# A change to a kernel

A Trainium2 kernel in raw Bass. Each change is traced through the code before it is run; then its result is given, and at the end why.

## The inputs

From the reference program:

~~~python
D_MODEL = 1024
BATCH = 1
SEQ = 1024
DEPTH = 2
GRID_W = 64
CTX_LEN = 256
N_MIXERS = 3
EPS = 1e-6
N_MOD = 6
N_HEADS = 16
HEAD_DIM = D_MODEL // N_HEADS
N_KV_HEADS = 4
Q_GROUP = N_HEADS // N_KV_HEADS
Q_BLOCK = 128
ROPE_THETA = 10000.0
POOL_WINDOWS = (2, 4, 8, 16)
N_POOL_GROUPS = len(POOL_WINDOWS)
POOL_GROUP_DIM = D_MODEL // N_POOL_GROUPS
SGU_CHUNK = 128
SGU_WIDTH = D_MODEL
SGU_GROUPS = 8
SGU_GROUP_DIM = SGU_WIDTH // SGU_GROUPS
FFN_HIDDEN = 2816
CONV_WIDTH = 3
kernel_name = "hybrid_interleaved_diffusion_trunk"
_drawn_inputs = setup_inputs
def setup_inputs(seed: int = 0) -> dict:
    key = jax.random.key(seed)
    ks = iter(jax.random.split(key, 32))
    D, F = D_MODEL, FFN_HIDDEN
    n_a = len(range(0, DEPTH, N_MIXERS))
    n_b = len(range(1, DEPTH, N_MIXERS))
    n_c = len(range(2, DEPTH, N_MIXERS))
    nrm = lambda shape, s: jax.random.normal(next(ks), shape, jnp.float32) * s
    gain = lambda shape: 1.0 + nrm(shape, 0.02)
    qkv_w = (N_HEADS + 2 * N_KV_HEADS) * HEAD_DIM
    return {
        "x": nrm((BATCH, SEQ, D), 1.0),
        "c": nrm((BATCH, D), 1.0),
        "ctx": nrm((BATCH, CTX_LEN, D), 1.0),
        "c_ctx": nrm((D,), 1.0),
        "ada_w": nrm((DEPTH, D, N_MOD * D), 0.5 * D ** -0.5),
        "ada_b": nrm((DEPTH, N_MOD * D), 0.02),
        "norm_w": gain((DEPTH, 2, D)),
        "attn_wqkv": nrm((n_a, D, qkv_w), D ** -0.5),
        "attn_q_gain": gain((n_a, HEAD_DIM)),
        "attn_k_gain": gain((n_a, HEAD_DIM)),
        "attn_wo": nrm((n_a, N_HEADS * HEAD_DIM, D), (N_HEADS * HEAD_DIM) ** -0.5),
        "pool_w": nrm((n_b, N_POOL_GROUPS, POOL_GROUP_DIM, POOL_GROUP_DIM), POOL_GROUP_DIM ** -0.5),
        "pool_b": nrm((n_b, D), 0.02),
        "pool_scale": 1.0 + nrm((n_b, D), 0.1),
        "sgu_w_in": nrm((n_c, D, 2 * SGU_WIDTH), D ** -0.5),
        "sgu_v_gain": gain((n_c, SGU_WIDTH)),
        "sgu_w_s": nrm((n_c, SGU_GROUPS, SGU_CHUNK, SGU_CHUNK), SGU_CHUNK ** -0.5),
        "sgu_b_s": 1.0 + nrm((n_c, SGU_GROUPS, SGU_CHUNK), 0.1),
        "sgu_w_out": nrm((n_c, SGU_WIDTH, D), SGU_WIDTH ** -0.5),
        "ffn_w_up": nrm((DEPTH, D, 2 * F), D ** -0.5),
        "ffn_conv_w": nrm((DEPTH, CONV_WIDTH, 2 * F), CONV_WIDTH ** -0.5),
        "ffn_conv_b": nrm((DEPTH, 2 * F), 0.02),
        "ffn_w_down": nrm((DEPTH, F, D), F ** -0.5),
        "final_norm": gain((D,)),
    }
def setup_inputs(seed=0):
    import zlib
    import numpy as np
    out = dict(_drawn_inputs(seed))
    spreads = {}
    factors = {'ctx': 8.0,
     'c_ctx': 2.861,
     'norm_w': 5.513,
     'attn_q_gain': 8.0,
     'attn_k_gain': 8.0,
     'pool_b': 64.0,
     'ffn_conv_b': 6.916,
     'final_norm': 8.16}
    for name, (base, spread) in spreads.items():
        noise = np.random.default_rng([zlib.crc32(name.encode()), seed]).standard_normal(out[name].shape)
        drawn = base * np.exp(spread * noise) if base else spread * noise
        out[name] = __import__('jax').numpy.asarray(drawn.astype(out[name].dtype))
    for name, factor in factors.items():
        out[name] = (out[name] * factor).astype(out[name].dtype)
    return out
~~~

## The kernel

This version passes the check below. Parts that the changes do not touch are left out, as marked.

~~~python
import concourse.bass as bass
from concourse import mybir
from contextlib import ExitStack
def hybrid_trunk(nc, x, c, ctx, c_ctx, ada_w, ada_b, norm_w, wqkv, q_gain, k_gain, wo,
                 pool_w, pool_b, pool_scale, w_up, conv_w, conv_b, w_down, final_norm,
                 rope_cos, rope_sin, pool_edge, out):
    fp32 = mybir.dt.float32
    fp32r = mybir.dt.float32r
    ALU = mybir.AluOpType
    ACT = mybir.ActivationFunctionType
    AX = mybir.AxisListType
    P = 128
    NT, D = x.shape[1], x.shape[2]
    NC = ctx.shape[1]
    TT, CT, FT = NT // P, NC // P, D // P
    KT = TT + CT
    NK = KT * P
    HD = q_gain.shape[1]
# ... lines 19 to 21 left out
    HALF = 512
    FH = w_down.shape[1]
    HT = FH // P
    NI = HT // 2
    UC = 256
    MT = 6 * FT
    NU = 6 * D // UC
# ... lines 29 to 33 left out
    U_K, U_V, U_Q, U_WO = 0, 1, 2, 6
    NQU = NH * HD // UC
    NWO = D // UC
    U_F0 = U_WO + NWO
    U_POOL = U_F0 + 3 * NI
    U_F1 = U_POOL + 1
    KB = 1024
    base = (nc.sbuf_base + 63) // 64 * 64
    es = ExitStack()
    with es:
        def at(name, shape, off, dt=fp32):
            return nc.alloc_sbuf_tensor_at(name, shape, dt, offset=base + int(off))
        def sem(name):
            return es.enter_context(nc.semaphore(name))
# ... lines 48 to 50 left out
        qa = [at(f"qa{i}", [P, NT], 4 * KB * i, fp32r) for i in range(2)]
        qb = [at(f"qb{i}", [P, NT], (8 + 4 * i) * KB, fp32r) for i in range(2)]
        ka = [at(f"ka{i}", [P, NK], (16 + 5 * i) * KB, fp32r) for i in range(2)]
        kb = [at(f"kb{i}", [P, NK], (26 + 5 * i) * KB, fp32r) for i in range(2)]
# ... lines 55 to 89 left out
        SQ = [sq_a, sq_y, sq_b, sq_y]
        S_BANK = [4, 0, 4, 0]
        o_sb = [at(f"o_sb{i}", [P, D], (4 * i) * KB) for i in range(4)]
        fn_bc = at("fn_bc", [P, D], 201 * KB)
        tabs = [at(f"tab{i}", [P, TT, HD], (191 + 2 * i) * KB) for i in range(4)]
        p32 = [at(f"p32_{i}", [P, 2 * HALF], (191 + 4 * i) * KB) for i in range(2)]
        acc = [at(f"acc{i}", [P, UC], (199 + i) * KB) for i in range(2)]
        id_r = at("id_r", [P, P], 199 * KB, fp32r)
        s1 = at("s1", [P, HALF], 201 * KB)
        s2 = at("s2", [P, HALF], 203 * KB)
# ... lines 100 to 114 left out
        ident = small("ident", P)
        one = small("one", 1)
        eps = small("eps", 1)
# ... lines 118 to 125 left out
        std = small("std", KT)
        rstd = small("rstd", KT)
        mx = [at(f"mx{i}", [P, 3 * TT], 199.5 * KB + 96 * i) for i in range(2)]
        mxr = at("mxr", [P, TT], 199.5 * KB + 192)
        mneg = [at(f"mneg{i}", [P, TT], 199.5 * KB + 224 + 32 * i, fp32r) for i in range(2)]
# ... lines 131 to 134 left out
        ps = es.enter_context(nc.psum_tensor("ps", [P, 8, HALF], fp32))
        def wide(b, n=2):
            return ps[:, b:b + n, :].rearrange("p a b -> p (a b)")
        rows_in = sem("rows_in"); c_in = sem("c_in"); gain_in = sem("gain_in"); rope_in = sem("rope_in")
        x_in = [sem("x_in0"), sem("x_in1")]; ctx_in = sem("ctx_in"); conv1_in = sem("conv1_in")
        edge_in = sem("edge_in"); xre_in = [sem("xre_in0"), sem("xre_in1")]; out_done = [sem(f"out_done{i}") for i in range(4)]; fn_in = sem("fn_in")
        ada_in = [sem("ada_in0"), sem("ada_in1")]; adae_in = [sem(f"adae_in{u}") for u in range(8)]
        raw_in = [sem(f"raw_in{i}") for i in range(3)]
        hi_step = sem("hi_step")
        unit_here = sem("unit_here")
        w_split = sem("w_split")
        id_ready = sem("id_ready"); cst_init = sem("cst_init"); rows_t = sem("rows_t"); cst_ready = sem("cst_ready")
        csil_ready = sem("csil_ready"); vstep = sem("vstep"); astep = sem("astep")
        acc_dve = sem("acc_dve"); acc_pool = sem("acc_pool"); pstep = sem("pstep")
        ada_sum = sem("ada_sum"); adac_sum = sem("adac_sum"); adaf_sum = sem("adaf_sum"); adaf_out = sem("adaf_out"); mod_ready = sem("mod_ready")
        x_sq = sem("x_sq"); x_rstd = sem("x_rstd"); x_scaled = sem("x_scaled")
        xt_ready = sem("xt_ready"); t_ready = sem("t_ready"); h_split = sem("h_split")
        blk = sem("blk"); kq_out = sem("kq_out"); ssq_ready = sem("ssq_ready"); kq_std = sem("kq_std")
        roped = sem("roped"); v_hi_ready = sem("v_hi_ready"); v_out = sem("v_out"); tab_ready = sem("tab_ready")
# ... lines 154 to 159 stand in the diff
        oT_ps = sem("oT_ps"); oT_hi = sem("oT_hi"); oT_lo = sem("oT_lo")
        xr_ps = sem("xr_ps"); xr_out = sem("xr_out"); wo_ps = sem("wo_ps"); wo_out = sem("wo_out")
        sq_ready = sem("sq_ready"); sq_added = sem("sq_added"); sq_used = sem("sq_used"); ss_std = sem("ss_std"); ss_rstd = sem("ss_rstd")
        bc_ready = sem("bc_ready"); nt_ready = sem("nt_ready"); n_hi = sem("n_hi"); n_lo = sem("n_lo"); n_lo_p = sem("n_lo_p")
        up_ps = sem("up_ps"); y_ready = sem("y_ready"); cv_half = sem("cv_half"); cv_done = sem("cv_done")
        silu_ready = sem("silu_ready"); g_ready = sem("g_ready"); g_hi_ready = sem("g_hi_ready"); g_lo_ready = sem("g_lo_ready")
        dn_ps = sem("dn_ps"); dn_out = sem("dn_out")
        hp_ready = sem("hp_ready"); pooled = sem("pooled"); pooled_p = sem("pooled_p"); pmstep = sem("pmstep"); nl_step = sem("nl_step"); pmdstep = sem("pmdstep")
        pad_ready = sem("pad_ready"); pl_ps = sem("pl_ps"); pl_t = sem("pl_t"); pl_out = sem("pl_out")
        fin_ps = sem("fin_ps"); fin_out = sem("fin_out")
        NP_ = TT // 2
        BLKS = [(U_K, p) for p in range(NP_ + 1)] + [(U_V, p) for p in range(NP_ + 1)] \
            + [(U_Q + u, p) for u in range(NQU) for p in range(NP_)]
        KQ = [b for b, (u, _) in enumerate(BLKS) if u != U_V]
        VB = [b for b, (u, _) in enumerate(BLKS) if u == U_V]
        EARLY = 2 * D // UC
        NQA = D // UC * 2
        U_WA = EARLY + NQA
        U_FA = 2 * NU - 2 * (NI - 1)
        NWA = U_FA - U_WA
# ... lines 180 to 190 stand in the diff
        def acc_at(u):
            if u < U_WA:
                return acc[u % 2], (u - 2 if u >= EARLY + 2 else None)
            k = u - U_WA
            return acc_w[k % 6], (u - 6 if k >= 6 else None)
        SLOT = [u % 2 for u in range(U_F0)] + ([0, 1] + [0, 2, 1] * (NI - 1) + [2]) + [1] + ([0, 1] + [0, 2, 1] * (NI - 1) + [2])
        NUNITS = len(SLOT)
# ... lines 198 to 202 left out
        def unit_src(u):
# ... lines 204 to 207 left out
            if u < U_WO:
                return cols_of(wqkv[0], (u - U_Q) * UC)
            if u < U_F0:
                return cols_of(wo[0], (u - U_WO) * UC)
            if u == U_POOL:
                return pool_w[0].rearrange("g (t p) e -> p (g t) e", p=P)
        def used(u):
            if u < U_WO:
                return blk, max(b for b, (v, _) in enumerate(BLKS) if v == u) + 1
            if u < U_F0:
                return wo_ps, 4 * (u - U_WO + 1)
            if u == U_POOL:
                return pl_ps, 2 * FT
            l, v = (0, u - U_F0) if u < U_POOL else (1, u - U_F1)
            if v == 3 * NI - 1:
                return dn_ps, 2 * FT * NI * (l + 1)
            i, kind = (0, 2 * v) if v < 2 else ((v + 1) // 3, (v + 1) % 3)
            assert kind != 1
            return up_ps, 4 * NI * l + 4 * i + kind + 2
# ... lines 227 to 233 stand in the diff
            return raw[s][:, :].rearrange("p (t n) -> p t n", n=UC)
        def hl(s):
            return (w_hi[s][:, :].rearrange("p (t n) -> p t n", n=UC),
                    w_lo[s][:, :].rearrange("p (t n) -> p t n", n=UC))
        def hl_down(s):
            return (w_hi[s][:, :].rearrange("p (t n) -> p t n", n=D),
                    w_lo[s][:, :].rearrange("p (t n) -> p t n", n=D))
# ... lines 241 to 244 left out
        NM = 3 * TT
# ... lines 246 to 258 left out
        FB = [U_F0, U_F1]
        block = es.enter_context(nc.Block())
        def mix_tiles(e, win, hp, f0, step, done, lo_done, between=()):
            n = [0]
            def link(ins):
                n[0] += 1
                ins.then_inc(step, 1)
                e.wait_ge(step, n[0])
# ... lines 267 to 274 left out
            for i in range(HF):
# ... lines 276 to 288 left out
                for lev in range(g + 1):
# ... lines 290 to 295 left out
                    link(e.tensor_tensor(win[d][:, at0[d] - m:at0[d] + NT + m], s_[:, so - lo_:so - lo_ + NT + 2 * m],
# ... lines 297 to 315 left out
        def _(sp):
            def ada(u):
                l, v = divmod(u, NU)
                if u < EARLY:
                    sp.dma_start(ada_e[u][:, :, :], ada_w[l][:, v * UC:(v + 1) * UC].rearrange("(p t) n -> p t n", t=FT)
                                 ).then_inc(adae_in[u], 16)
                    return
                if u == EARLY + 1:
                    sp.wait_ge(acc_dve, NE)
                    sp.wait_ge(acc_pool, NE)
                if u >= EARLY + 2:
                    sp.wait_ge(*acc_of(u - 2))
                sp.dma_start(ada_raw[u % 2][:, :, :],
                             ada_w[l][:, v * UC:(v + 1) * UC].rearrange("(p t) n -> p t n", t=FT)
                             ).then_inc(ada_in[u % 2], 16)
            def load(u):
                n_, prev = nth(u)
                if prev is not None:
                    sp.wait_ge(w_split, prev + 1)
# ... lines 335 to 356 left out
            def load_up(l, s, col, n_wait):
                if n_wait is not None:
                    sp.wait_ge(w_split, n_wait)
                sp.dma_start(raw3(s), w_up[l][:, bass.ds(col, UC)].rearrange("(t p) n -> p t n", p=P)
                             ).then_inc(raw_in[s], 16)
            def load_down(l, row, n_wait, n_ada=None):
                sp.wait_ge(w_split, n_wait)
# ... lines 364 to 377 left out
            sp.wait_ge(acc_dve, NE + len(DVE_ADA))
            sp.wait_ge(acc_pool, NPA)
            for l in range(2):
                b = FB[l]
                if l == 1:
                    sp.wait_ge(w_split, nth(U_POOL)[1] + 1)
# ... lines 384 to 386 left out
                with sp.Fori(1, NI) as i:
                    load_up(l, 0, i * UC, i * 3 + (b - 2))
                    load_down(l, (i - 1) * UC, i * 3 + (b - 2), i * 2 + (NPA - 2) if l == 0 else None)
                    if l == 0:
                        sp.wait_ge(w_split, i * 3 + (b + 1))
# ... lines 392 to 396 left out
            for t in range(TT):
                sp.wait_ge(fin_out, t + 1)
                sp.dma_start(out[0, t * P:(t + 1) * P, :], o_sb[t % 4][:, :]).then_inc(out_done[t % 4], 16)
            for o in out_done:
                sp.wait_ge(o, 16 * TT // 4)
        @block.gpsimd
        def _(pool):
# ... lines 404 to 409 left out
            def split_unit(s, n_raw, last, k):
# ... lines 411 to 414 left out
                split(w_hi[s][:, :], w_lo[s][:, :], raw[s][:, :], w_split, k)
            pool.memset(ident[:, :], 0.0).then_inc(id_ready, 1)
            pool.wait_ge(id_ready, 1)
            pool.affine_select(out=ident[:, :], in_=ident[:, :], compare_op=ALU.not_equal, fill=1.0,
                               base=0, pattern=[[-1, P]], channel_multiplier=1).then_inc(id_ready, 1)
            def weigh(w, c0, dst, link, inc):
# ... lines 421 to 423 left out
                while n > 1:
                    link(pool.tensor_tensor(w[:, 0:n, :], w[:, 0:n, :], w[:, n:2 * n, :], ALU.add))
                    n //= 2
                return pool.tensor_tensor(dst[:, :], w[:, 0, :], w[:, 1, :], ALU.add)
            def ada(u):
                if u == 1:
                    pool.wait_ge(csil_ready, 1)
                if u >= EARLY:
                    pool.wait_ge(ada_in[u % 2], 16 * ((u - EARLY) // 2 + 1))
                    if acc_at(u)[1] is not None:
                        pool.wait_ge(ada_sum, acc_at(u)[1] + 1)
                else:
                    pool.wait_ge(adae_in[u], 16)
                    pool.wait_ge(acc_dve, u // 2 + 1)
                def inc(ins, t):
                    chain[0] += 1
                    ins.then_inc(pstep, 1)
                    if t == FT - 1:
                        pool.wait_ge(pstep, chain[0])
                weigh(ada_e[u] if u < EARLY else ada_raw[u % 2], FT if u < EARLY else 0,
                      acc_c[u // 2] if u < EARLY else acc_at(u)[0], lambda ins: inc(ins, FT - 1), inc).then_inc(acc_pool, 1)
            def split_next(u):
                n_, prev = nth(u)
                if u == 1:
                    pool.wait_ge(mod_ready, 2)
                split_unit(SLOT[u], 16 * n_, None if prev is None else used(prev), u)
            ada(1)
            split_next(0)
            for u in range(3, EARLY, 2):
                ada(u)
            split_next(1)
            for u in range(EARLY, U_WA, 2):
                ada(u)
                if u in SPLIT_AT:
# ... lines 458 to 463 stand in the diff
                    pool.wait_ge(pv_step, s - 2)
                pool.tensor_scalar(p_hi[s % 3][:, :], p32[s % 2][:, :], 1.0, 1.0, ALU.mult, ALU.mult
                                   ).then_inc(phi_ready, 1)
                pool.wait_ge(phi_ready, s + 1)
                pool.tensor_tensor(p_lo[s % 3][:, LC:], p32[s % 2][:, LC:], p_hi[s % 3][:, LC:].bitcast(fp32),
                                   ALU.subtract).then_inc(plo2_ready, 1)
            for u in [v for v in POOL_ADA if v >= U_WA]:
# ... lines 471 to 477 stand in the diff
                    pool.wait_ge(adaf_out, i)
                pool.sem_inc(unit_here, 1)
                base_ = chain[0]
                m = [0]
                def inc(ins, t):
                    m[0] += 1
                    ins.then_inc(pstep, 1)
                    if t == FT - 1:
                        pool.wait_ge(pstep, i * (2 * PER_UNIT) + ((z - 2) * PER_UNIT + m[0] + base_))
                weigh(raw3(2), 0, acc_f[z], lambda ins: inc(ins, FT - 1), inc).then_inc(acc_pool, 1)
# ... lines 488 to 497 left out
            for l in range(2):
                b = FB[l]
                if l == 1:
                    split_next(U_POOL)
                    split_next(U_F1)
                    mix_tiles(pool, win_p, hp_p, 0, pmstep, pooled_p, n_lo_p)
                    split_next(U_F1 + 1)
# ... lines 505 to 516 left out
        def _(act):
# ... lines 518 to 529 left out
            for hf in range(2):
                act.dma_start(x_tok[:, hf * TT // 2:(hf + 1) * TT // 2, :],
# ... lines 532 to 543 left out
            for t in range(KT):
                if t % (TT // 2) == 0:
                    act.wait_ge(x_in[t * 2 // TT] if t < TT else ctx_in, 16)
# ... lines 547 to 550 left out
            act.activation(std[:, :], ss[:, :], ACT.Sqrt, bias=eps[:, :], scale=1.0 / D).then_inc(x_sq, 1)
# ... lines 552 to 554 left out
            for n_ in range(3 * FT):
                f, part = n_ % FT, n_ // FT
                w = HALF if part < 2 else NC
# ... lines 558 to 566 left out
            for b, (u, p) in enumerate(BLKS):
                act.wait_ge(blk, b + 1)
                src = ps[:, b % 4, :].rearrange("p (a n) -> p a n", a=2)
                if u == U_V:
                    if vb == 0:
                        act.wait_ge(roped, kq)
# ... lines 573 to 577 left out
                if kq >= 1:
                    act.wait_ge(roped, kq)
                else:
                    act.wait_ge(h_split, 3 * FT)
                act.activation(s1[:, :], ps[:, b % 4, :], ACT.Square).then_inc(kq_out, 1)
                act.wait_ge(ssq_ready, kq + 1)
                act.activation(std[:, 0:8], ss[:, 0:8], ACT.Sqrt, bias=eps[:, :], scale=1.0 / HD).then_inc(kq_std, 1)
                kq += 1
            def k_copy(j):
                act.wait_ge(kT_ready, j + 1)
                if j >= 2:
                    act.wait_ge(s_ps, (j - 1) * GQ * KT)
                act.activation(ka[j % 2][0:HD, :], wide(5, 3)[0:HD, 0:NK], ACT.Copy).then_inc(k_hi_ready, 1)
                act.wait_ge(k_hi_ready, 2 * j + 1)
                act.activation(kb[j % 2][0:HD, :], ka[j % 2][0:HD, :].bitcast(fp32), ACT.Copy).then_inc(k_hi_ready, 1)
            def q_copy(h):
                act.wait_ge(qT_ready, h + 1)
                if h >= 2:
                    act.wait_ge(s_ps, (h - 1) * KT)
                act.activation(qa[h % 2][0:HD, :], wide(6)[0:HD, :], ACT.Copy).then_inc(q_hi_ready, 1)
                act.wait_ge(q_hi_ready, 2 * h + 1)
                act.activation(qa[h % 2][HD:2 * HD, :], qa[h % 2][0:HD, :].bitcast(fp32), ACT.Copy).then_inc(q_hi_ready, 1)
            def mrow(h):
                act.wait_ge(mrow_ps, h + 1)
                act.activation(qb[h % 2][HD:HD + 1, :], wide(6)[0:1, :], ACT.Copy).then_inc(mrow_ready, 1)
            def exps(s):
                act.wait_ge(s_ps, 2 * s + 2)
                if s >= 2:
                    act.wait_ge(plo_ready, s - 1)
                    act.wait_ge(plo2_ready, s - 1)
                b = 2 * (s % 2)
                act.activation(p32[s % 2][:, :], wide(b), ACT.Exp, scale=SCALE).then_inc(p_ready, 1)
            def o_copy(n_):
                act.wait_ge(pv_step, (n_ + 1) * (KT // 2))
# ... lines 612 to 619 stand in the diff
                h, e = divmod(s, NS)
                if s % HS == 0 and s > 0:
                    o_copy(s // HS - 1)
                if s > 0 and new_k(s - 1) is not None:
                    k_copy(new_k(s - 1))
                if e == NS - 1 and h + 2 < NH:
                    q_copy(h + 2)
                if s + 2 < NH * NS:
                    exps(s + 2)
                if e == ROW and h + 1 < NH:
                    mrow(h + 1)
            o_copy(2 * NH - 1)
            for n_ in range(2 * FT):
                f, hf = n_ // 2, n_ % 2
                act.wait_ge(oT_ps, n_ + 1)
                act.activation(h_hi[:, f, hf * HALF:(hf + 1) * HALF], ps[:, n_ % 4, :], ACT.Copy).then_inc(oT_hi, 1)
            for n_ in range(2 * FT):
                f, hf = n_ % FT, n_ // FT
                act.wait_ge(xr_ps, n_ + 1)
                act.activation(xT[:, f, hf * HALF:(hf + 1) * HALF], ps[:, 4 + n_ % 2, :], ACT.Copy).then_inc(xr_out, 1)
# ... lines 640 to 645 left out
            def norm_std(k):
                act.wait_ge(sq_used, k + 1)
                act.activation(std[:, 0:TT], ps[:, S_BANK[k], 0:TT], ACT.Sqrt, bias=eps[:, :], scale=1.0 / D).then_inc(ss_std, 1)
# ... lines 649 to 653 left out
            def ffn(l):
                ub, hb, db = 4 * NI * l, 2 * NI * l, 16 * NI * l
                def y(j, gate, i):
# ... lines 657 to 665 left out
                    act.activation(t[:, :], wide(2 * j), ACT.Identity,
# ... lines 667 to 743 left out
        def _(dve):
            chain = [0]
            def link(ins):
                chain[0] += 1
                ins.then_inc(vstep, 1)
                dve.wait_ge(vstep, chain[0])
            dve.memset(one[:, :], 1.0).then_inc(cst_init, 1)
            dve.memset(eps[:, :], EPS).then_inc(cst_init, 1)
            dve.wait_ge(rows_t, 1)
            dve.tensor_copy(cst[:, :], ps[:, 6, 0:2 * MT + 7 * FT + NCONV]).then_inc(cst_ready, 1)
            def ada(u):
                if u < EARLY:
                    dve.wait_ge(adae_in[u], 16)
                else:
                    dve.wait_ge(ada_in[u % 2], 16 * ((u - EARLY) // 2 + 1))
                if u == 1:
                    dve.wait_ge(csil_ready, 1)
                if u >= EARLY and acc_at(u)[1] is not None:
                    dve.wait_ge(ada_sum, acc_at(u)[1] + 1)
                dst = acc_x[u // 2] if u < EARLY else acc_at(u)[0]
                src = ada_e[u] if u < EARLY else ada_raw[u % 2]
                for t in range(FT):
                    w, s_ = src[:, t, :], csil[:, t:t + 1]
                    if t == 0:
                        ins = dve.tensor_scalar(dst[:, :], w, s_, None, ALU.mult)
                    else:
                        ins = dve.scalar_tensor_tensor(out=dst[:, :], in0=w, scalar=s_, in1=dst[:, :],
                                                       op0=ALU.mult, op1=ALU.add)
                    if t < FT - 1:
                        link(ins)
                ins.then_inc(acc_dve, 1)
# ... lines 775 to 778 left out
            def rotary_tables():
                dve.wait_ge(gain_in, 32)
                dve.wait_ge(rope_in, 32)
                for n_ in range(2):
                    g = gains[:, n_:n_ + 1, :]
                    dve.tensor_tensor(tabs[2 * n_][:, :, :], cosT[:, :, :], g.to_broadcast((P, TT, HD)), ALU.mult)
                    for r in range(2):
                        for s_ in range(2):
                            o0, i0 = 32 * r + 16 * s_, 32 * r + 16 * (1 - s_)
                            ins = dve.tensor_tensor(tabs[2 * n_ + 1][:, :, o0:o0 + 16], sinT[:, :, o0:o0 + 16],
                                                    gains[:, n_:n_ + 1, i0:i0 + 16].to_broadcast((P, TT, 16)), ALU.mult)
                ins.then_inc(tab_ready, 1)
            for u in range(1, EARLY, 2):
                ada(u)
                if u == 5:
                    dve.wait_ge(x_sq, KT + 1)
                    dve.reciprocal(rstd[:, :], std[:, :]).then_inc(x_rstd, 1)
                    rotary_tables()
            dve.wait_ge(ada_sum, EARLY)
            dve.wait_ge(cst_ready, 1)
            link(dve.tensor_tensor(mod[0][:, 0:2 * FT], ps[:, 7, 0:2 * FT], cst[:, 0:2 * FT], ALU.add))
            norm_gain(nA[0], 0, mod[0][:, FT:2 * FT]).then_inc(mod_ready, 1)
            for n_ in range(3 * FT):
                f, part = n_ % FT, n_ // FT
                w = HALF if part < 2 else NC
                hi = h_hi[:, f, part * HALF:part * HALF + w] if part < 2 else ch_hi[:, f, :]
                lo = h_lo[:, f, part * HALF:part * HALF + w] if part < 2 else ch_lo[:, f, :]
                if n_ == MODC_AT:
                    dve.wait_ge(adac_sum, 1)
                    link(dve.tensor_tensor(modc[:, :], ps[:, 7, MT:MT + 2 * FT], cst[:, 0:2 * FT], ALU.add))
# ... lines 809 to 814 left out
                link(dve.tensor_copy(hi, t0[n_ % 2][:, 0:w]))
# ... lines 816 to 818 left out
            for b, (u, p) in enumerate(BLKS):
                if u == U_V:
                    if vb == 0:
                        dve.wait_ge(roped, kq)
                        dve.memset(v_hl[:, :, :, HD:HD + 2].bitcast(fp32), 1.0)
                    dve.wait_ge(v_hi_ready, vb + 1)
                    dve.tensor_tensor(v_hl[:, 2 * p:2 * p + 2, :, HD + 2:VW],
                                      heads(ps[:, b % 4, :].rearrange("p (a n) -> p a n", a=2)),
                                      v_hl[:, 2 * p:2 * p + 2, :, 0:HD].bitcast(fp32), ALU.subtract).then_inc(v_out, 1)
                    vb += 1
                else:
                    dst = k_tok[:, 2 * p:2 * p + 2, :] if u == U_K else q_tok[:, 2 * p:2 * p + 2, (u - U_Q) * UC:(u - U_Q + 1) * UC]
                    s1h = s1[:, :].rearrange("p (a d) -> p a d", d=HD)
                    dve.wait_ge(kq_out, kq + 1)
                    dve.tensor_reduce(ss[:, 0:8], s1h, AX.X, ALU.add).then_inc(ssq_ready, 1)
                    dve.wait_ge(kq_std, kq + 1)
                    link(dve.reciprocal(rstd[:, 0:8], std[:, 0:8]))
                    dh = heads(dst)
                    link(dve.tensor_tensor(dh, dh, rstd[:, 0:8].rearrange("p (a h o) -> p a h o", a=2, o=1)
                                           .to_broadcast((P, 2, 4, HD)), ALU.mult))
                    if u == U_K and p == NP_:
                        dve.tensor_tensor(dst.rearrange("p a (h d) -> p (a h) d", d=HD),
                                          dst.rearrange("p a (h d) -> p (a h) d", d=HD),
                                          gains[:, 1:2, :].to_broadcast((P, 8, HD)), ALU.mult).then_inc(roped, 1)
                    else:
# ... lines 844 to 847 left out
                        for a in range(2):
                            for s_ in range(2):
# ... lines 850 to 852 left out
                                ins = dve.tensor_tensor(sv[:, :, :, s_, :], dv[:, :, :, 1 - s_, :],
                                                        tv[:, :, :, s_, :].to_broadcast((P, 4, 2, 16)), ALU.mult)
                        link(ins)
                        dve.tensor_tensor(dst, s1[:, :].rearrange("p (a n) -> p a n", a=2),
                                          s2[:, :].rearrange("p (a n) -> p a n", a=2), ALU.add).then_inc(roped, 1)
                    kq += 1
                if ADA_AT.get(b) in DVE_ADA:
                    ada(ADA_AT[b])
            dve.wait_ge(ada_sum, U_WA)
# ... lines 862 to 871 stand in the diff
                                  ka[j % 2][0:HD, :].bitcast(fp32), ALU.subtract).then_inc(k_lo_ready, 1)
            def q_lo(h):
                dve.wait_ge(q_hi_ready, 2 * h + 1)
                dve.tensor_tensor(qb[h % 2][0:HD, :], wide(6)[0:HD, :],
                                  qa[h % 2][0:HD, :].bitcast(fp32), ALU.subtract).then_inc(q_lo_ready, 1)
# ... lines 877 to 888 stand in the diff
                dve.tensor_tensor(p_lo[s % 3][:, 0:LC], p32[s % 2][:, 0:LC], p_hi[s % 3][:, 0:LC].bitcast(fp32),
                                  ALU.subtract).then_inc(plo_ready, 1)
            def o_norm(n_):
                h, hf = divmod(n_, 2)
                dve.wait_ge(o_turned, n_ + 1)
                src = ps[:, 5, 0:4 * (HD + 2)].rearrange("p (t d) -> p t d", d=HD + 2)
                link(dve.reciprocal(rden[:, :].rearrange("p (t o) -> p t o", o=1), src[:, :, HD:HD + 1]))
                dve.tensor_tensor(q_tok[:, 4 * hf:4 * hf + 4, h * HD:(h + 1) * HD], src[:, :, 0:HD],
# ... lines 897 to 904 stand in the diff
            for n_ in range(3):
                maxes(1, n_)
            for s in range(NH * NS):
                h, e = divmod(s, NS)
                if s > 0 and new_k(s - 1) is not None:
                    k_lo(new_k(s - 1))
                if e == NS - 1 and h + 2 < NH:
                    q_lo(h + 2)
                g, ns = pieces(s)
                for n_ in ns[0:1]:
                    maxes(g, n_)
                if s + 1 < NH * NS:
                    p_low(s + 1)
                for n_ in ns[1:3]:
                    maxes(g, n_)
                if ns and ns[-1] == NM - 1:
# ... lines 921 to 924 left out
            for n_ in range(2 * FT):
                f, hf = n_ // 2, n_ % 2
                dve.wait_ge(oT_hi, n_ + 1)
                dve.tensor_tensor(h_lo[:, f, hf * HALF:(hf + 1) * HALF], ps[:, n_ % 4, :],
                                  h_hi[:, f, hf * HALF:(hf + 1) * HALF].bitcast(fp32), ALU.subtract).then_inc(oT_lo, 1)
# ... lines 930 to 935 left out
            for g in range(NG):
# ... lines 937 to 940 left out
                xs = xT[:, f, hf * HALF:(hf + 1) * HALF]
                dve.scalar_tensor_tensor(out=xs, in0=ps[:, g % 4, :], scalar=mod[0][:, 2 * FT + f:2 * FT + f + 1],
                                         in1=xs, op0=ALU.mult, op1=ALU.add).then_inc(wo_out, 1)
                for u in WO_ADA.get(g, ()):
                    ada(u)
# ... lines 946 to 948 left out
            dve.wait_ge(ada_sum, U_FA)
            dve.tensor_tensor(mod[1][:, 0:2 * NA1], ps[:, 7, 0:2 * NA1], cst[:, MT:MT + 2 * NA1], ALU.add).then_inc(adaf_out, 1)
            link(dve.tensor_tensor(mod[0][:, 2 * U_WA:MT], ps[:, 7, 2 * U_WA:MT], cst[:, 2 * U_WA:MT], ALU.add))
            norm_gain(nA[2], 1, mod[0][:, 4 * FT:5 * FT]).then_inc(mod_ready, 1)
            def norm_rstd(k):
                dve.wait_ge(ss_std, k + 1)
                dve.reciprocal(rstd[:, 0:TT], std[:, 0:TT]).then_inc(ss_rstd, 1)
            def norm_t(k, m, A_):
# ... lines 957 to 965 left out
                dve.scalar_tensor_tensor(out=t_buf[m % R][:, :], in0=xT[:, f, :], scalar=A_[:, f:f + 1],
                                         in1=wide(6), op0=ALU.mult, op1=ALU.mult).then_inc(nt_ready, 1)
# ... lines 968 to 1051 left out
            for n_ in range(2 * FT):
# ... lines 1053 to 1055 left out
                dve.tensor_tensor(xs, xs, t_buf[n_ % 2][:, 0:HALF], ALU.add).then_inc(pl_out, 1)
# ... lines 1057 to 1072 left out
        def _(pe):
            def product(dst, terms, first=True, last=True):
                n_ = len(terms)
                for k, (ah, al, bh, bl) in enumerate(terms):
                    pe.matmul(dst, ah, bh, start=(k == 0 and first), stop=False)
                    pe.matmul(dst, ah, bl, start=False, stop=False)
                    mm = pe.matmul(dst, al, bh, start=False, stop=(k == n_ - 1 and last))
                return mm
            pe.wait_ge(rows_in, 16 * 8)
            pe.wait_ge(id_ready, 2)
# ... lines 1083 to 1085 left out
            pe.transpose(ps[:, 6, C_CV + 4 * HT:C_CV + 8 * HT], rows[0:4 * HT, 3, :], ident[0:4 * HT, 0:4 * HT]).then_inc(rows_t, 1)
            def ada(u):
                if u == 0:
                    pe.wait_ge(cst_init, 2)
                    pe.wait_ge(csil_ready, 1)
                if u == EARLY:
                    pe.wait_ge(mod_ready, 2)
                v = u % NU
                if u < EARLY and u % 2 == 0:
                    pe.wait_ge(adae_in[u], 16)
                    for j in range(UC // P):
                        q = 2 * v + j
                        for t in range(FT):
                            mm = pe.matmul(ps[:, 7, q:q + MT + 1:MT], ada_e[u][:, t, j * P:(j + 1) * P],
                                           csil[:, t:t + FT + 1:FT], start=t == 0, stop=t == FT - 1)
                    mm.then_inc(ada_sum, 1)
                    return
                if u < EARLY:
                    pe.wait_ge(acc_dve, u // 2 + 1)
                else:
                    pe.wait_ge(*acc_of(u))
                src = acc_x[u // 2] if u < EARLY else acc_at(u)[0]
                for j in range(UC // P):
                    mm = pe.matmul(ps[:, 7, 2 * v + j:2 * v + j + 1], src[:, j * P:(j + 1) * P],
                                   one[:, :], start=True, stop=True)
                mm.then_inc(ada_sum, 1)
            for u in range(EARLY):
                ada(u)
            def turn_x(n_):
# ... lines 1115 to 1117 left out
                if n_ % FT == 0:
                    pe.wait_ge(x_scaled, TT // 2 * (part + 1) if part < 2 else KT)
                if n_ >= 3:
                    pe.wait_ge(t_ready, n_ - 2)
                for t in range(TT // 2 if part < 2 else CT):
                    src = x_tok[:, part * TT // 2 + t, f * P:(f + 1) * P] if part < 2 else c_tok[:, t, f * P:(f + 1) * P]
                    mm = pe.transpose(ps[:, 4 + n_ % 3, t * P:(t + 1) * P], src, ident[:, :])
                mm.then_inc(xt_ready, 1)
# ... lines 1126 to 1129 left out
            for v in range(1, EARLY, 2):
                for j in range(UC // P):
                    mm = pe.matmul(ps[:, 7, MT + 2 * v + j:MT + 2 * v + j + 1], acc_c[v // 2][:, j * P:(j + 1) * P],
                                   one[:, :], start=True, stop=True)
            mm.then_inc(adac_sum, 1)
            for b, (u, p) in enumerate(BLKS):
                if u < U_WO and (b == 0 or BLKS[b - 1][0] != u):
                    pe.wait_ge(w_split, u + 1)
                if u == U_K:
                    pe.wait_ge(h_split, FT * (p // (NP_ // 2) + 1))
                if b >= 4:
                    c_ = b - 4
                    if BLKS[c_][0] == U_V:
                        pe.wait_ge(v_out, VB.index(c_) + 1)
                    else:
                        pe.wait_ge(kq_out, KQ.index(c_) + 1)
                bh, bl = hl(SLOT[u])
                for a in range(2):
                    t = 2 * p + a
                    if p < NP_:
# ... lines 1150 to 1152 left out
                    mm = product(ps[:, b % 4, a * UC:(a + 1) * UC], terms)
                mm.then_inc(blk, 1)
                for n_ in TURN_AT.get(b, ()):
                    turn_x(n_)
                if b - 2 in ADA_AT:
                    ada(ADA_AT[b - 2])
            def turn_k(j):
                for t in range(KT):
                    mm = pe.transpose(wide(5, 3)[0:HD, t * P:(t + 1) * P], k_tok[:, t, j * HD:(j + 1) * HD], ident[:, :])
                mm.then_inc(kT_ready, 1)
            def turn_q(h):
                for t in range(TT):
                    mm = pe.transpose(wide(6)[0:HD, t * P:(t + 1) * P], q_tok[:, t, h * HD:(h + 1) * HD], ident[:, :])
                mm.then_inc(qT_ready, 1)
# ... lines 1167 to 1173 stand in the diff
                    pe.wait_ge(k_lo_ready, h // GQ + 1)
                if g >= 2:
                    pe.wait_ge(mx_red, g - 1)
                pe.matmul(ps[:, 6 + g % 2, 0:w], qa[h % 2][:, t * P:(t + 1) * P],
                          ka[h // GQ % 2][:, piece * HALF:piece * HALF + w], start=True, stop=True).then_inc(mx_ps, 1)
            def max_row(h):
                pe.wait_ge(mneg_ready, h + 1)
                for t in range(TT):
                    mm = pe.matmul(wide(6)[0:1, t * P:(t + 1) * P], mneg[h % 2][:, t:t + 1], id_r[:, :], start=True, stop=True)
                mm.then_inc(mrow_ps, 1)
            def scores(s, a):
# ... lines 1185 to 1193 left out
                A_, B_ = ka[h // GQ % 2], kb[h // GQ % 2]
                qs = slice(hf * HALF, (hf + 1) * HALF)
                ks = slice((2 * kp + a) * P, (2 * kp + a + 1) * P)
                dst = ps[:, 2 * (s % 2) + a, :]
                pe.matmul(dst, A_[:, ks], qa[h % 2][:, qs], start=True, stop=False)
                pe.matmul(dst, B_[0:HD + 1, ks], qb[h % 2][0:HD + 1, qs], start=False, stop=True).then_inc(s_ps, 1)
            def values(s, a):
# ... lines 1201 to 1210 left out
                cs = slice(a * HALF, (a + 1) * HALF)
# ... lines 1212 to 1215 left out
                mm = pe.matmul(ps[0:HD + 1, 4, :], v1, p_lo[s % 3][:, cs], start=False, stop=en, skip_group_check=True)
                if a == 1:
                    mm.then_inc(pv_step, 1)
            def turn_o(n_):
                pe.wait_ge(o_copied, n_ + 1)
                if n_ >= 1:
                    pe.wait_ge(o_ready, n_)
                for t in range(4):
# ... lines 1224 to 1238 stand in the diff
            turn_q(1)
            for n_ in range(3):
                max_scores(1, n_)
            for s in range(NH * NS):
                h, e = divmod(s, NS)
                g, ns = pieces(s)
                if s + 2 < NH * NS:
                    scores(s + 2, 0)
                    for n_ in ns[0:1]:
                        max_scores(g, n_)
# ... lines 1249 to 1252 left out
                for n_ in ns[1:2]:
                    max_scores(g, n_)
                values(s, 1)
                for n_ in ns[2:3]:
                    max_scores(g, n_)
# ... lines 1258 to 1269 left out
            def norm_sum(k):
                pe.wait_ge(sq_added, (k + 1) * (FT - 1))
                for t in range(TT):
                    mm = pe.matmul(ps[:, S_BANK[k], t:t + 1], SQ[k][0][:, t * P:(t + 1) * P], one[:, :],
                                   start=True, stop=True)
                mm.then_inc(sq_used, 1)
            for n_ in range(2 * FT):
# ... lines 1277 to 1283 left out
                for t in range(4):
                    mm = pe.transpose(ps[:, n_ % 4, t * P:(t + 1) * P], q_tok[:, 4 * hf + t, f * P:(f + 1) * P], ident[:, :])
                mm.then_inc(oT_ps, 1)
            def turn_xre(n_):
# ... lines 1288 to 1292 left out
                for t in range(4):
                    mm = pe.transpose(ps[:, 4 + n_ % 2, t * P:(t + 1) * P], x_re[hf][:, t, f * P:(f + 1) * P], ident[:, :])
                mm.then_inc(xr_ps, 1)
            for n_ in range(FT):
                turn_xre(n_)
            for g in range(NG):
                u, o, hf = U_WO + g // 4, g // 2 % 2, g % 2
                if g < FT:
                    turn_xre(FT + g)
                if g % 4 == 0:
                    pe.wait_ge(w_split, u + 1)
                if g < 4:
                    pe.wait_ge(oT_lo, 2 * FT)
                else:
                    pe.wait_ge(wo_out, g - 3)
                ah, al = hl(SLOT[u])
# ... lines 1309 to 1316 stand in the diff
                for t in range(TT):
                    mm = pe.matmul(wide(6)[:, t * P:(t + 1) * P], rstd[:, t:t + 1].to_broadcast((P, P)), ident[:, :],
                                   start=True, stop=True)
                mm.then_inc(bc_ready, 1)
            def ffn(l):
                b, ub, hb, db = FB[l], 4 * NI * l, 2 * NI * l, 16 * NI * l
                def up(gate, i, u):
                    s = gate
                    ah, al = hl(s)
                    pe.wait_ge(w_split, u + 1)
                    for j in range(2):
# ... lines 1328 to 1331 left out
                        for hf in range(2):
                            hs_ = slice(hf * HALF, (hf + 1) * HALF)
                            mm = product(ps[:, 2 * j + hf, :], [(ah[:, k, cs], al[:, k, cs], h_hi[:, k, hs_], h_lo[:, k, hs_]) for k in range(FT)])
                        mm.then_inc(up_ps, 1)
                def ada_sums(i):
                    pe.wait_ge(acc_pool, i * 2 + NPA)
                    pe.wait_ge(dn_out, i * 16 - 3)
                    for z in range(2):
                        for j in range(UC // P):
                            mm = pe.matmul(ps[:, 4, 2 * z + j:2 * z + j + 1], acc_f[z][:, j * P:(j + 1) * P],
                                           one[:, :], start=True, stop=True)
                    mm.then_inc(adaf_sum, 1)
                def down(i, u, last=False):
# ... lines 1345 to 1347 left out
                    pe.wait_ge(w_split, u + 1)
                    pe.wait_ge(g_lo_ready, i * 2 + (hb + 2))
                    for n_ in range(16):
# ... lines 1351 to 1353 left out
                        fs, hs_ = slice(f * P, (f + 1) * P), slice(hf * HALF, (hf + 1) * HALF)
# ... lines 1355 to 1359 left out
                pe.wait_ge(w_split, b + 1)
                for k in range(FT):
                    pe.wait_ge((n_lo, n_lo_p)[k % 2], 2 * l * HF + k // 2 + 1)
                    for n_ in range(4):
                        cs, hs_ = slice(n_ // 2 * P, (n_ // 2 + 1) * P), slice(n_ % 2 * HALF, (n_ % 2 + 1) * HALF)
                        mm = product(ps[:, n_, :], [(ah[:, k, cs], al[:, k, cs], h_hi[:, k, hs_], h_lo[:, k, hs_])],
                                     first=k == 0, last=k == FT - 1)
                        if k == FT - 1 and n_ % 2:
                            mm.then_inc(up_ps, 1)
# ... lines 1369 to 1388 left out
            pe.transpose(ps[:, 5, 4 * HT:8 * HT], rows1[0:4 * HT, 1, :], ident[0:4 * HT, 0:4 * HT]).then_inc(rows_t, 1)
            pe.wait_ge(w_split, U_POOL + 1)
# ... lines 1391 to 1405 left out
            for t in range(TT):
                if t >= 3:
                    pe.wait_ge(fin_out, t - 2)
                for f in range(FT):
                    mm = pe.transpose(wide(2 + 2 * (t % 3))[:, f * P:(f + 1) * P], xT[:, f, t * P:(t + 1) * P], ident[:, :])
                mm.then_inc(fin_ps, 1)
# ... lines 1412 to 1446 left out
~~~

## The check

Each version is built for the chip and then run in the instruction-level simulator with its race detector on. The run must end, and the outputs must be finite and agree with the reference within bounds. A version can fail by a data race, a semaphore race, a deadlock, NaN or inf, wrong values, a read of memory that it has not written, or a refusal by the build. The simulator fills memory that was never written with NaN and refuses most reads of bytes that still belong to an earlier tile.

## Change 1, to the kernel above

~~~diff
--- before.py
+++ after.py
@@ -154,6 +154,7 @@
         kT_ready = sem("kT_ready"); k_hi_ready = sem("k_hi_ready"); k_lo_ready = sem("k_lo_ready")
         qT_ready = sem("qT_ready"); q_hi_ready = sem("q_hi_ready"); q_lo_ready = sem("q_lo_ready")
         mx_ps = sem("mx_ps"); mx_red = sem("mx_red"); mneg_ready = sem("mneg_ready")
+        mx0_ps = sem("mx0_ps"); mx0_red = sem("mx0_red"); ones_ready = sem("ones_ready")
         mrow_ps = sem("mrow_ps"); mrow_ready = sem("mrow_ready")
         s_ps = sem("s_ps"); p_ready = sem("p_ready"); phi_ready = sem("phi_ready"); plo_ready = sem("plo_ready"); plo2_ready = sem("plo2_ready")
         pv_step = sem("pv_step"); o_copied = sem("o_copied"); o_turned = sem("o_turned"); o_ready = sem("o_ready")
@@ -180,11 +181,11 @@
         NA1 = U_FA - NU
         ADA_AT = {2 + 3 * i: EARLY + i for i in range(NQA)}
         NG = NWO * 4
-        POOL_ADA = range(EARLY, U_WA + 8, 2)
+        POOL_ADA = range(EARLY, U_WA + 4, 2)
         DVE_ADA = [u for u in range(EARLY, U_FA) if u not in POOL_ADA]
         NE = EARLY // 2
         ada_e = ada_e + [ada_raw[1]]
-        WO_ADA = {g: [u] for g, u in zip((0, 1, 3, 5, 7, 8, 9, 10, 11), [u for u in DVE_ADA if u >= U_WA])}
+        WO_ADA = {g: [u] for g, u in zip((0, 2, 3, 4, 5, 6, 7, 8, 9, 10), [u for u in DVE_ADA if u >= U_WA])}
         def acc_of(u):
             sem_, units = (acc_pool, POOL_ADA) if u in POOL_ADA else (acc_dve, DVE_ADA)
             return sem_, NE + len([v for v in units if v <= u])
@@ -227,7 +228,7 @@
         TURN_AT = {0: range(FT + 3, 2 * FT), 1: range(2 * FT, 2 * FT + 3), 2: range(2 * FT + 3, 3 * FT)}
         MODC_AT = 2 * FT
         SPLIT_AT = {EARLY: 2, EARLY + 2: 3, EARLY + 4: 4, EARLY + 6: 5}
-        SPLIT_WO = {U_WA: U_WO + 2, U_WA + 4: U_WO + 3}
+        SPLIT_WO = {U_WA + 2: U_WO + 2}
         NPA = NE + len(POOL_ADA)
         R2 = [0, 3 * (NI - 1) + 1]
         def raw3(s):
@@ -458,6 +459,11 @@
                     split_next(SPLIT_AT[u])
             for u in range(2 + len(SPLIT_AT), U_WO + 2):
                 split_next(u)
+            pool.wait_ge(blk, len(BLKS))
+            pool.wait_ge(w_split, U_WO + 2)
+            for i in range(2):
+                pool.memset(kb[i][HD:HD + 1, :].bitcast(fp32), 1.0).then_inc(ones_ready, 1)
+                pool.wait_ge(ones_ready, i + 1)
             for s in range(NH * NS):
                 pool.wait_ge(p_ready, s + 1)
                 if s >= 3:
@@ -471,7 +477,7 @@
                 ada(u)
                 if u in SPLIT_WO:
                     split_next(SPLIT_WO[u])
-            split_next(U_F0); split_next(U_F0 + 1)
+            split_next(U_WO + 3); split_next(U_F0); split_next(U_F0 + 1)
             def ada_ffn(i, z):
                 pool.wait_ge(raw_in[2], i * 48 + (16 * z - 16))
                 if z == 0:
@@ -612,8 +618,11 @@
                 if n_ >= 2:
                     act.wait_ge(o_turned, n_ - 1)
                 act.activation(o_t[n_ % 2][0:HD + 1, :], ps[0:HD + 1, 4, :], ACT.Copy).then_inc(o_copied, 1)
+            act.wait_ge(blk, len(BLKS))
+            k_copy(0); q_copy(0)
+            act.activation(std[:, 8:9], eps[:, :], ACT.Exp)
+            mrow(0)
             act.wait_ge(roped, len(KQ))
-            k_copy(0); q_copy(0); mrow(0)
             exps(0); exps(1)
             q_copy(1)
             for s in range(NH * NS):
@@ -862,10 +871,7 @@
             dve.tensor_tensor(mod[0][:, 2 * FT:2 * U_WA], ps[:, 7, 2 * FT:2 * U_WA], cst[:, 2 * FT:2 * U_WA], ALU.add
                               ).then_inc(mod_ready, 1)
             dve.wait_ge(id_ready, 2)
-            dve.tensor_copy(id_r[:, :], ident[:, :])
-            for i in range(2):
-                ins = dve.memset(kb[i][HD:HD + 1, :].bitcast(fp32), 1.0)
-            ins.then_inc(id_ready, 1)
+            dve.tensor_copy(id_r[:, :], ident[:, :]).then_inc(id_ready, 1)
             def k_lo(j):
                 dve.wait_ge(k_hi_ready, 2 * j + 1)
                 dve.tensor_tensor(ka[j % 2][HD:2 * HD, :], wide(5, 3)[0:HD, 0:NK],
@@ -877,12 +883,15 @@
             def maxes(h, n_):
                 t, piece = divmod(n_, 3)
                 w = min(HALF, NK - piece * HALF)
-                g = h * 3 * TT + n_
+                g = (h - 1) * NM + n_
                 dve.wait_ge(mx_ps, g + 1)
                 dve.tensor_reduce(mx[h % 2][:, n_:n_ + 1], ps[:, 6 + g % 2, 0:w], AX.X, ALU.max).then_inc(mx_red, 1)
             def neg_max(h):
-                dve.wait_ge(mx_red, (h + 1) * 3 * TT)
-                link(dve.tensor_reduce(mxr[:, :], mx[h % 2][:, :].rearrange("p (t k) -> p t k", k=3), AX.X, ALU.max))
+                if h > 0:
+                    dve.wait_ge(mx_red, h * NM)
+                    link(dve.tensor_reduce(mxr[:, :], mx[h % 2][:, :].rearrange("p (t k) -> p t k", k=3), AX.X, ALU.max))
+                else:
+                    dve.wait_ge(mx0_red, TT)
                 dve.tensor_scalar(mneg[h % 2][:, :], mxr[:, :], -1.0, None, ALU.mult).then_inc(mneg_ready, 1)
             def p_low(s):
                 dve.wait_ge(phi_ready, s + 1)
@@ -897,8 +906,9 @@
                                   rden[:, :].rearrange("p (t o) -> p t o", o=1).to_broadcast((P, 4, HD)),
                                   ALU.mult).then_inc(o_ready, 1)
             k_lo(0); q_lo(0)
-            for n_ in range(NM):
-                maxes(0, n_)
+            for t in range(TT):
+                dve.wait_ge(mx0_ps, t + 1)
+                dve.tensor_reduce(mxr[:, t:t + 1], wide(3 * (t % 2), 3)[:, 0:NK], AX.X, ALU.max).then_inc(mx0_red, 1)
             neg_max(0)
             p_low(0)
             q_lo(1)
@@ -1167,7 +1177,7 @@
             def max_scores(h, n_):
                 t, piece = divmod(n_, 3)
                 w = min(HALF, NK - piece * HALF)
-                g = h * NM + n_
+                g = (h - 1) * NM + n_
                 if n_ == 0:
                     pe.wait_ge(q_hi_ready, 2 * h + 2)
                     pe.wait_ge(q_lo_ready, h + 1)
@@ -1224,15 +1234,27 @@
                     mm = pe.transpose(ps[:, 5, t * (HD + 2):t * (HD + 2) + HD + 1], o_t[n_ % 2][0:HD + 1, t * P:(t + 1) * P],
                                       ident[0:HD + 1, 0:HD + 1])
                 mm.then_inc(o_turned, 1)
-            pe.wait_ge(roped, len(KQ))
-            pe.wait_ge(id_ready, 3)
+            pe.wait_ge(roped, 2 * NP_ + 1)
             pe.wait_ge(mod_ready, 3)
             turn_k(0)
             pe.wait_ge(k_lo_ready, 1)
             turn_q(0)
-            for n_ in range(NM):
-                max_scores(0, n_)
+            pe.wait_ge(q_hi_ready, 2)
+            pe.wait_ge(q_lo_ready, 1)
+            pe.wait_ge(v_out, len(VB))
+            pe.wait_ge(kq_out, len(KQ))
+            for t in range(TT):
+                if t >= 2:
+                    pe.wait_ge(mx0_red, t - 1)
+                for piece in range(3):
+                    w = min(HALF, NK - piece * HALF)
+                    mm = pe.matmul(ps[:, 3 * (t % 2) + piece, 0:w], qa[0][:, t * P:(t + 1) * P],
+                                   ka[0][:, piece * HALF:piece * HALF + w], start=True, stop=True)
+                mm.then_inc(mx0_ps, 1)
+            pe.wait_ge(id_ready, 3)
             max_row(0)
+            pe.wait_ge(mx0_red, TT)
+            pe.wait_ge(ones_ready, 2)
             for s in range(2):
                 scores(s, 0); scores(s, 1)
             pe.wait_ge(mrow_ready, 1)
@@ -1309,8 +1331,8 @@
                 cs, hs_ = slice(o * P, (o + 1) * P), slice(hf * HALF, (hf + 1) * HALF)
                 product(ps[:, g % 4, :], [(ah[:, k, cs], al[:, k, cs], h_hi[:, k, hs_], h_lo[:, k, hs_]) for k in range(FT)]
                         ).then_inc(wo_ps, 1)
-                if U_WA <= U_WA + g - 3 < U_FA:
-                    ada(U_WA + g - 3)
+                if 0 <= g - 4 < NWA:
+                    ada(U_WA + g - 4)
             norm_sum(0)
             def norm_spread(k):
                 pe.wait_ge(ss_rstd, k + 1)
~~~

### Trace

**Step 1. The diff in order.**
- Three semaphores are added: mx0_ps, mx0_red, ones_ready.
- POOL_ADA becomes range(8, 20, 2), and WO_ADA gets ten g values.
- SPLIT_WO becomes {18: 8}, and unit 9 is split after the ada loop.
- Pool now writes row 64 of kb[0] and kb[1] ahead of its attention loop.
- ACT waits for blk 26, runs k_copy(0), q_copy(0), an Exp into std[:, 8:9] and mrow(0), and only then waits for roped.
- DVE drops the kb memsets, and id_ready reaches 3 on the id_r copy.
- Head 0's row maxima use banks 0-2 and 3-5, mxr and mx0_*. The mx_ps and mx_red counts now start at head 1.
- PE waits roped 9 instead of 21, and its ada goes from g-3 to g-4.

**Step 2. Constants.** TT=8, KT=10, NK=1280, NM=24, FT=8, EARLY=8, U_WA=16, U_FA=28, NWA=12, NP_=4, and BLKS has 5+5+16=26 entries. len(KQ)=21, len(VB)=5. POOL_ADA = 8,10,12,14,16,18, so NPA=10. DVE_ADA from 16 up is 17,19,20..27, ten units against ten g values; the zip loses none.

**Step 3. Ada on PE.** g=4 takes unit 16 and g=15 takes unit 27. NG=16, so all twelve are summed and `dve.wait_ge(ada_sum, U_FA)` can be met. DVE makes 17 at g=0, 19 at 2, 20 at 3, 21 at 4, 22 at 5, and 27 at 10. PE wants 17 at g=5, 20 at g=8 and 27 at g=15, always later.

**Step 4. Can the six acc_w slots block?** Unit 22 takes slot 0 and waits ada_sum 17, PE's ada(16) at g=4. DVE is then at g=5, which needs wo_ps 6, so PE has already passed g=4. Unit 24 at g=7 waits 19, PE's ada(18) at g=6. Unit 27 at g=10 waits 22, ada(21) at g=9. Each source is at or before the product DVE has just consumed. No cycle here.

**Step 5. ada_raw refills.** `sp.wait_ge(*acc_of(u - 2))`: unit 18 waits Pool's 16, 19 waits DVE's 17 at g=0, 20 waits Pool's 18, 21 waits 19 at g=2, 22 waits 20 at g=3, and 23 waits 21 at g=4. DVE consumes 20 at g=3 and 22 at g=5. Pool runs 16 and 18 before split 8, and neither has a slot predecessor. acc_of recomputes its counts from the new sets.

**Step 6. Splits.** Unit 8 reuses slot 0 after unit 6: used gives wo_ps 4. PE reaches g=3 with no need of Pool beyond splits 6 and 7. Unit 9 wants wo_ps 8: g≤7 needs wo_out 4 and PE's ada(16..18) at g=4..6, all available before split 9. PE wants w_split 9 at g=8 and 10 at g=12. Units 10 and 11 want wo_ps 12 and 16. Order 8, 9, 10, 11 keeps w_split consecutive. Would SP issue load(10), which waits w_split 9, ahead of the fetch for unit 18? That order is in the left out SP lines and stays open; load(8) and load(9) need only w_split 7 and 8.

**Step 7. FFN ada counts.** ada_sums waits `i * 2 + NPA` and load_down waits `i * 2 + (NPA - 2)`; both follow NPA=10. The pstep wait uses base_=chain[0], which shrinks with the two removed Pool units. Consistent.

**Step 8. roped 9.** Entries 1-5 are K, 6-9 are unit U_Q, heads 0-3. turn_k(0) reads k_tok (complete at 5) and turn_q(0) reads head 0 (complete at 9). Later heads: values depend on Pool's phi, which depends on exps, issued after `act.wait_ge(roped, len(KQ))`; turn_q(4) is much later. Also mod_ready 3 comes from DVE after its whole block loop and covers its read of bank 7 before turn_k writes banks 5-7.

**Step 9. Banks for head 0.** Blocks b=22..25 occupied banks 2,3,0,1. ACT's Square on each raises kq_out, and PE waits 21 as well as v_out 5. Bank 4 held turn_x results, consumed before h_split 24, which PE awaited at the last K block. Bank 5 held turn_k: k_lo_ready 1 follows k_hi_ready 1, so both readers of wide(5,3) are done. Closed.

**Step 10. The loop.** t=0 writes banks 0-2 (512, 512, 256 columns) and t=1 writes 3-5. t=2 waits mx0_red 1, t=7 waits 6. DVE waits mx0_ps t+1 and reads 1280 columns: exactly those written. The increment is on the last of three matmuls; the Trainium skill's TensorE page states that MATMULs complete in program order. DVE reads banks other than the ones PE is writing, so no collision. ka[0] rows 64-127 come with k_lo_ready 1, and qa[0] with q_hi_ready 2.

**Step 11. neg_max(0).** It waits mx0_red 8, so all of mxr is landed before tensor_scalar; this replaces the link. mxr lies inside acc[0]'s KiB, last read by PE's ada(14), before ada_sum 16. For h=1, mx_red 24 equals 24 maxes; h=15 gives 360. g = (h-1)*24+n keeps its parity on PE and DVE, since 24 is even, and both use the same number. g=0 has no mx_red wait, but `n_ == 0` waits both q reads of banks 6-7.

**Step 12. max_row and scores.** max_row(0) writes banks 6-7 after q_hi 2 and q_lo 1, so q's readers are finished; id_ready 3 covers id_r. Scores take banks 0-3 after mx0_red 8. turn_q(1) comes after mrow_ready 1. The wait in scores for row 64 of qb is left out.

**Step 13. Ones rows.** Does Pool overwrite live bytes at 26-36 KiB? The aliases are not printed. PE has finished every block at blk 26, and Pool's own splits to unit 7 have completed at w_split 8. PE takes `ones_ready` 2 before scores, and k_copy writes only rows 0-63. A [1, 1280] SBUF memset is legal on Pool, and `bitcast(fp32)` is retained.

**Step 14. ACT.** k_copy(0) no longer waits roped 21, but kT_ready 1 follows mod_ready 3, after DVE's blocks. The Exp writes std column 8; block readers use 0:8, and later norms use 0:TT=0:8. eps was written long before. The dummy result is finite and unread.

**Step 15. Circular wait at the start?** Pool's ones need blk 26, and blocks need splits 0-5 and Pool's ada 8-14, all issued earlier. ACT's mrow(0) needs mrow_ps, then mneg_ready 1, then mx0_red 8, then PE's loop, then q_copy(0), issued before mrow(0). No cycle.

**Step 16. Weighing.** No printed line fails. The riskiest new access is the write of banks 0-5 right after the blocks, closed by `pe.wait_ge(kq_out, len(KQ))`, v_out and k_lo_ready. What remains is unseen SP order, the kb aliases, and any left out mx_red wait with old numbering. The forecast is a pass.

Verdict before the run: it passes the check (chance of passing: 83 in 100).

### Result

The version passed the check.

## Why change 1 passed

A near version failed with a data race:

~~~text
RaceCondition: Serialization hazard (Pool instruction with Q7 core 4 writing SBUF partitions 64-79 then Pool instruction with Q7 core 0 writing SBUF partitions 64-79): the earlier instruction is Pool instruction #111 and engine Pool is only synchronized with Pool instructions through #110 when the current instruction issues; two Q7 cores both reading, or both writing, the same 16 SBUF partitions at the same time can corrupt data and hang the Pool engine (seen on trn2 hardware). Make the Pool engine wait for the earlier instruction's completion before it issues the current one.
Earlier instruction:
[cut]
~~~

From that version to this one:

~~~diff
--- before.py
+++ after.py
@@ -461,6 +461,8 @@
                 split_next(u)
             pool.wait_ge(blk, len(BLKS))
+            pool.wait_ge(w_split, U_WO + 2)
             for i in range(2):
                 pool.memset(kb[i][HD:HD + 1, :].bitcast(fp32), 1.0).then_inc(ones_ready, 1)
+                pool.wait_ge(ones_ready, i + 1)
             for s in range(NH * NS):
                 pool.wait_ge(p_ready, s + 1)
@@ -1233,6 +1235,5 @@
                                       ident[0:HD + 1, 0:HD + 1])
                 mm.then_inc(o_turned, 1)
-            pe.wait_ge(roped, NP_ + 1)
-            pe.wait_ge(roped, NP_ + 1 + NP_)
+            pe.wait_ge(roped, 2 * NP_ + 1)
             pe.wait_ge(mod_ready, 3)
             turn_k(0)
~~~

The place that could most easily have broken is Pool's new write of row 64 of `kb[0]`. The operand `kb[i][HD:HD + 1, :]` starts at partition 64, so Q7 core 0 writes there. A full-height Pool instruction starting at partition 0 has core 4 on partitions 64-79.

The near version reached the memset with only `pool.wait_ge(blk, len(BLKS))` behind the splits. Blocks need splits only up to unit 5, since PE waits `w_split` under `u < U_WO`. Units 6 and 7, the last from `range(2 + len(SPLIT_AT), U_WO + 2)`, were therefore not covered by it.

The message reports core 4 and then core 0 both writing partitions 64-79, with Pool synchronized only through #110 while #111 was the earlier instruction. #111 is likely the last instruction of unit 7's split, and the later one likely the first memset.

`pool.wait_ge(w_split, U_WO + 2)` waits for 8, one increment for each of units 0 to 7, and so covers that last instruction. After the memsets, `pool.wait_ge(ones_ready, i + 1)` orders the return to operands starting at partition 0.

The deciding rule comes from the message. The Trainium skill's GPSIMD reference supports it: consecutive Pool instructions are no barrier between Q7 cores. The passing kernel before the change did these memsets on DVE.

The trace in hindsight. The forecast was right. Step 13 came nearest to deciding it: it named "w_split 8" and `ones_ready` 2. It used them against live bytes and for PE's read, and never asked which Q7 core writes partition 64, so the real risk closed only by the way. Steps 6, 12, 13 and 16 left open SP's load order, the wait inside `scores`, the aliases of `kb`, and any left out `mx_red` wait. The run found no fault there under the checker's rules; the chip was not run.

To carry over. When a Pool memset on operands that start at a non-zero partition is put among Pool instructions that start at 0, check that Pool waits for the completion of the instruction just before it, and again before it returns to start 0. A wait on another engine's semaphore serves only if it implies that completion.
